# A change to a kernel

A Trainium2 kernel in raw Bass. Each change is traced through the code before it is run; then its result is given, and at the end why.

## The inputs

From the reference program:

~~~python
D_MODEL = 2048
BATCH = 1
SEQ = 256
DEPTH = 1
GLA_HEADS = 4
GLA_DK = D_MODEL // 2
GLA_DV = D_MODEL
GLA_HK = GLA_DK // GLA_HEADS
GLA_HV = GLA_DV // GLA_HEADS
GLA_RANK = 16
GLA_TAU = 16.0
GLA_CHUNK = 64
FOX_HEADS = 16
FOX_HD = D_MODEL // FOX_HEADS
FOX_BLOCK = 128
FOX_W = FOX_HEADS * FOX_HD
D_FF = 4 * D_MODEL
N_MOD = 6
EPS = 1e-6
IN_SIZES = (GLA_DK, GLA_DK, GLA_DV, GLA_DV, GLA_RANK,
            FOX_W, FOX_W, FOX_W, FOX_HEADS,
            D_MODEL, D_MODEL)
D_IN = 2 * GLA_DK + 2 * GLA_DV + GLA_RANK + 3 * FOX_W + FOX_HEADS + 2 * D_MODEL
kernel_name = "hybrid_gla_fox_adaln_block"
_drawn_inputs = setup_inputs
def setup_inputs(seed: int = 0) -> dict:
    key = jax.random.key(seed)
    ks = jax.random.split(key, 20)
    f32 = jnp.float32
    nrm = lambda k, shape, s: jax.random.normal(k, shape, f32) * s
    D = D_MODEL
    return {
        "x": nrm(ks[0], (BATCH, SEQ, D), 1.0),
        "c": nrm(ks[1], (BATCH, D), 1.0),
        "w_ada": nrm(ks[2], (DEPTH, D, N_MOD * D), 0.5 * D ** -0.5),
        "b_ada": nrm(ks[3], (DEPTH, N_MOD * D), 0.01),
        "g_norm1": 1.0 + nrm(ks[4], (DEPTH, D), 0.05),
        "w_in": nrm(ks[5], (DEPTH, D, D_IN), D ** -0.5),
        "w_gla_a_up": nrm(ks[6], (DEPTH, GLA_RANK, GLA_DK), GLA_RANK ** -0.5),
        "b_gla_a": 1.0 + nrm(ks[7], (DEPTH, GLA_DK), 0.5),
        "g_gla_out": 1.0 + nrm(ks[8], (DEPTH, GLA_HV), 0.05),
        "b_fox_f": 2.0 + nrm(ks[9], (DEPTH, FOX_HEADS), 1.0),
        "w_proj_gla": nrm(ks[10], (DEPTH, GLA_DV, D), GLA_DV ** -0.5),
        "w_proj_fox": nrm(ks[11], (DEPTH, FOX_W, D), FOX_W ** -0.5),
        "w_out": nrm(ks[12], (DEPTH, D, D), D ** -0.5),
        "g_norm2": 1.0 + nrm(ks[13], (DEPTH, D), 0.05),
        "w_ff1": nrm(ks[14], (DEPTH, D, D_FF), D ** -0.5),
        "w_ff2": nrm(ks[15], (DEPTH, D_FF, D), D_FF ** -0.5),
        "g_final": 1.0 + nrm(ks[16], (D,), 0.05),
    }
def setup_inputs(seed=0):
    import zlib
    import numpy as np
    out = dict(_drawn_inputs(seed))
    spreads = {}
    factors = {'b_ada': 3.465, 'g_norm1': 4.654, 'g_gla_out': 8.0, 'g_norm2': 8.0}
    for name, (base, spread) in spreads.items():
        noise = np.random.default_rng([zlib.crc32(name.encode()), seed]).standard_normal(out[name].shape)
        drawn = base * np.exp(spread * noise) if base else spread * noise
        out[name] = __import__('jax').numpy.asarray(drawn.astype(out[name].dtype))
    for name, factor in factors.items():
        out[name] = (out[name] * factor).astype(out[name].dtype)
    return out
~~~

## The kernel

This version passes the check below. Parts that the changes do not touch are left out, as marked.

~~~python
import concourse.bass as bass
from concourse import mybir
F32 = mybir.dt.float32
F32R = mybir.dt.float32r
ACT = mybir.ActivationFunctionType
ALU = mybir.AluOpType
AX_X = mybir.AxisListType.X
P = 128
D = 2048
S = 256
TT = S // P
KT = D // P
NB = 512
KU = 2
UG = KT // KU
LEAD = 3
# ... lines 17 to 21 left out
CH = 64
# ... lines 23 to 30 left out
HEAD = [("gg", 0), ("gv", 0), ("qk", 0)]
# ... lines 32 to 36 left out
NAME = HEAD + FOX + GLA + MIX + OUT + FF
SEC = {name: s for s, name in enumerate(NAME)}
TURN = {name: n for n, name in enumerate(name for name in NAME if name[0] in ("fq", "fk", "qk", "up"))}
G_FOX = UG * len(HEAD)
G_GLA = G_FOX + UG * len(FOX)
G_MIX = G_GLA + UG * len(GLA)
# ... lines 43 to 50 stand in the diff
_used = [0] * 6
for _s, _name in enumerate(NAME):
    BANKS[_name] = (2 * _s, 2 * _s + 1) if _s < 3 else (0, 1) if _s % 2 else (2, 3)
# ... lines 54 to 59 stand in the diff
MOD_AT = {}
def ride(ag, col, steps, mod):
    ADA_COL[ag] = col
    for mm, g in enumerate(steps):
        ADA_AT[g] = (ag, mm)
    MOD_AT[mod] = ag
for _it in range(4):
    _g = G_FOX + 24 * _it
    ride(8 + _it, 3 * D + _it * NB, [_g + u for u in (2, 5, 8, 11, 13, 15, 17, 19)], _g + 24)
# ... lines 69 to 75 left out
for _n in range(4):
    _g = G_OUT + 16 * _n
    ride(20 + _n, 5 * D + _n * NB, [_g + 2 * mm for mm in range(UG)], _g + 18)
POS_G, POS_A, STREAM = {}, {}, []
for _x in range(NG + LEAD):
    if _x < NG:
        POS_G[_x] = len(STREAM)
        STREAM.append(("g", _x))
    if _x - LEAD in ADA_AT:
        POS_A[ADA_AT[_x - LEAD]] = len(STREAM)
        STREAM.append(("a", ADA_AT[_x - LEAD]))
LANDED = []
# ... lines 88 to 94 stand in the diff
    offset = [base]
    def region(size):
        offset[0] += size
        assert offset[0] <= nc.sbuf_usable_end, (offset[0], nc.sbuf_usable_end)
        return offset[0] - size
    def at(name, shape, off, dt=F32):
        return nc.alloc_sbuf_tensor_at(name, shape, dt, offset=off)
# ... lines 102 to 109 left out
    hT = new("hT", [P, KT, 2, S], F32R)
    ro = region(KT * 2 * S * 4)
    obT = at("obT", [P, KT, 2, S], ro, F32R)
    small = at("small", [P, KT, CH], ro)
    shi = at("shi", [P, KT, CH], ro + 4096, F32R)
    slo = at("slo", [P, KT, CH], ro + 8192, F32R)
    r1 = region(KT * 2 * S * 4)
    oaT = at("oaT", [P, KT, 2, S], r1, F32R)
    x_in = at("x_in", [P, TT, D], r1)
    xT = at("xT", [P, KT, S], r1)
# ... lines 120 to 126 stand in the diff
    fs = at("fs", [P, 2, 3 * P], rm + 12288)
    qk_tok = at("qk_tok", [P, TT, NB], rm)
    mtok = at("mtok", [P, TT, D], rm)
    gate2 = at("gate2", [P, D], rm)
    gfin = at("gfin", [P, D], rm + 8192)
    gs = region(12288)
    gt = region(15360)
    gq, gk, gv, gg = ([at(n + "0", shape, r1 + 16384 + o)] + [at(n, shape, gs + o)] * 3
                      for n, shape, o in (("gq", [P, 2, S], 0), ("gk", [P, 2, S], 2048),
                                          ("gv", [P, TT, NB], 4096), ("gg", [P, TT, NB], 8192)))
    la = at("la", [P, TT, 2, NB], gs)
    fqk_tok = at("fqk_tok", [P, TT, NB], gs + 8192)
    qd = at("qd", [P, 2, S], gt)
    kd = at("kd", [P, 2, S], gt + 2048)
    ep = at("ep", [P, 2, S], gt + 4096)
    ki = at("ki", [P, 2, S], gt + 6144)
    qv1 = at("qv1", [P, 2, 2, CH], gt + 8192)
    qv2 = at("qv2", [P, 2, CH], gt + 9216)
# ... lines 145 to 150 stand in the diff
    ab = at("ab", [CH, S], gt + 7168)
    gl = at("gl", [RANK + 1, S], gt + 8192)
    nct = at("nct", [FH, S], gt + 7168)
    nch = at("nch", [FH, S], gt + 5120, F32R)
    ncl = at("ncl", [FH, S], gt + 6144, F32R)
    ones_r = at("ones_r", [2, P], gt + 4096, F32R)
    tri = at("tri", [P, P], gt + 9216)
    tri16 = at("tri16", [P, P], gt + 9728)
    fm = at("fm", [P, 3 * P], gt + 10240)
# ... lines 160 to 172 left out
    ones = new("ones", [P, P])
# ... lines 174 to 177 left out
    tmp = new("tmp", [P, NB])
    acc = new("acc", [P, 2, NB])
    bi = new("bi", [P, NB])
    gout = new("gout", [P, HV])
    modc = new("modc", [P, 4, KT])
    gcol = new("gcol", [P, 2, KT])
    cond = new("cond", [P, KT])
# ... lines 185 to 190 left out
    nst = new("nst", [P, 6, 2])
    nsq = new("nsq", [P, 4, TT])
    fst = new("fst", [P, 2, 6])
    ps = [nc.alloc_psum_tensor(f"ps{i}", [P, 512], F32) for i in range(8)]
# ... lines 195 to 199 left out
    s_bf = nc.alloc_semaphore("s_bf")
    s_bi = nc.alloc_semaphore("s_bi")
    s_rowcum = nc.alloc_semaphore("s_rowcum")
    s_xl = nc.alloc_semaphore("s_xl")
# ... lines 204 to 210 stand in the diff
    s_mask = nc.alloc_semaphore("s_mask")
    s_init = nc.alloc_semaphore("s_init")
    s_zero = nc.alloc_semaphore("s_zero")
    s_vt = nc.alloc_semaphore("s_vt")
    s_gcol = nc.alloc_semaphore("s_gcol")
# ... lines 216 to 218 left out
    s_nss = nc.alloc_semaphore("s_nss")
# ... lines 220 to 225 left out
    s_nms = nc.alloc_semaphore("s_nms")
    s_ny = nc.alloc_semaphore("s_ny")
    s_nr = nc.alloc_semaphore("s_nr")
    s_xna = nc.alloc_semaphore("s_xna")
    s_xnd = nc.alloc_semaphore("s_xnd")
    s_xt = nc.alloc_semaphore("s_xt")
    s_xte = nc.alloc_semaphore("s_xte")
    s_adp = nc.alloc_semaphore("s_adp")
    s_acol = nc.alloc_semaphore("s_acol")
    s_ap = nc.alloc_semaphore("s_ap")
    s_hh = nc.alloc_semaphore("s_hh")
    s_hl = nc.alloc_semaphore("s_hl")
    s_ada = nc.alloc_semaphore("s_ada")
    s_asum = nc.alloc_semaphore("s_asum")
    s_modmm = nc.alloc_semaphore("s_modmm")
    s_mod = nc.alloc_semaphore("s_mod")
# ... lines 242 to 298 left out
    w_ada_v = w_ada[0].rearrange("(p k) n -> p k n", k=KT)
# ... lines 300 to 322 left out
    def landed(pos):
        return LANDED[pos]
    def bank(name, h):
        return BANKS[name][h]
    def bank_done(eng, name, h):
        if h == 0:
            eng.wait_ge(s_bank, SEC[name] + 1)
        else:
# ... lines 331 to 353 stand in the diff
                    load_bias(what[0], ADA_COL[what[0]])
                if pos >= RING:
                    kind_, what_ = STREAM[pos - RING]
                    if kind_ == "g":
                        sp.wait_ge(s_lo, what_ + 1)
                    else:
                        sp.wait_ge(s_ada, what_[0] * (2 * UG) + 2 * what_[1] + 2)
                r = raw[pos % RING]
                if kind == "a":
                    ag, mm = what
                    sp.dma_start(r[:], w_ada_v[:, KU * mm:KU * mm + KU, ADA_COL[ag]:ADA_COL[ag] + NB]
                                 ).then_inc(s_raw[pos % RING], 16)
                else:
                    parts = source(what)
                    n = NB // len(parts)
                    for a, src in enumerate(parts):
# ... lines 370 to 384 stand in the diff
                    sp.dma_start(small[:, :, 32:32 + FH], w_in_v[:, :, C_FL:C_FL + FH]).then_inc(s_small, 16)
                load(pos)
            for h in range(2):
                half = slice(h * (D // 2), (h + 1) * (D // 2))
                for t, done in enumerate((s_yo, s_ya)):
                    sp.wait_ge(done, h + 1)
                    sp.dma_start(out_v[:, t, half], xl[:, t, half]).then_inc(s_out, 16)
# ... lines 392 to 397 stand in the diff
            nc.gpsimd.memset(neghalf[:], -0.5)
            nc.gpsimd.memset(mhi[:], BIG)
            nc.gpsimd.memset(mlo[:], -BIG)
            nc.gpsimd.memset(tri[:], 1.0)
# ... lines 402 to 418 left out
            def norm_pow(r):
                pool.wait_ge(s_nms, r + 1)
                nc.gpsimd.tensor_tensor(nst[:, 2, :], nst[:, 1, :], neghalf[:], ALU.pow).then_inc(s_ny, 1)
            def gla_pow(h):
                pool.wait_ge(s_gms, h + 1)
                nc.gpsimd.tensor_tensor(nst[:, 2, :], nst[:, 1, :], neghalf[:], ALU.pow).then_inc(s_gy, 1)
            def fold(ag):
                pool.wait_ge(s_ada, (ag + 1) * (2 * UG))
                nc.gpsimd.tensor_tensor(acc[:, 0, :], acc[:, 0, :], acc[:, 1, :], ALU.add).then_inc(s_asum, 1)
# ... lines 428 to 444 left out
        def _(act):
            act.dma_start(cond[:], c[0].rearrange("(p k) -> p k", k=KT)).then_inc(s_c, 16)
            act.dma_start(vrow[0:KT, :], g_norm1[0].rearrange("(k n) -> k n", n=P)).then_inc(s_vrow, 16)
            act.dma_start(vrow[KT:2 * KT, :], g_norm2[0].rearrange("(k n) -> k n", n=P)).then_inc(s_vrow, 16)
            act.wait_ge(s_c, 16)
            nc.scalar.activation(ctmp[:], cond[:], ACT.Exp, scale=-1.0).then_inc(s_ce, 1)
            act.wait_ge(s_x, 16)
# ... lines 452 to 460 stand in the diff
                if g >= NG:
                    return
                act.wait_ge(s_raw[POS_G[g] % RING], landed(POS_G[g]))
                if g >= WRING:
                    act.wait_ge(s_pe, g - WRING + 1)
                nc.scalar.activation(whi[g % WRING][:], raw[POS_G[g] % RING][:], ACT.Copy).then_inc(s_hi, 1)
            act.wait_ge(s_nr, 4)
            nc.scalar.activation(xn[:, 1, :], x_in[:, 1, :], ACT.Copy, scale=nst[:, 5, 1:2]).then_inc(s_xna, 1)
            act.wait_ge(s_xna, 1)
            for n in range(8):
                t, b = n // 4, n % 4
# ... lines 472 to 482 stand in the diff
                    nc.scalar.activation(dst(h), ps[bank(name, h)][:], func, scale=scale
                                         ).then_inc(s_bk[bank(name, h)], 1)
            tok = lambda t_: lambda h: t_[:, h, :]
            def stage(name, dst):
                for t in range(TT):
                    bank_done(act, name, t)
                    nc.scalar.activation(dst[:, t, :], ps[bank(name, t)][:], ACT.Copy).then_inc(s_stage, 1)
# ... lines 490 to 530 left out
            def small_hi():
                act.wait_ge(s_small, 32)
                act.wait_ge(s_zero, 1)
                nc.scalar.activation(shi[:], small[:], ACT.Copy).then_inc(s_shi, 1)
# ... lines 535 to 551 left out
            def decay_evac():
                for b in range(4):
                    act.wait_ge(s_bt, b + 1)
                    nc.scalar.activation(bT[:, 2 * b:2 * b + 2, :],
                                         ps[4 + b][:].rearrange("p (a n) -> p a n", a=2),
                                         ACT.Copy).then_inc(s_btd, 1)
# ... lines 558 to 568 left out
            def fox_turned(n):
# ... lines 570 to 572 left out
                nc.scalar.activation(pT[:], ps[5][:, 0:3 * P], ACT.Copy).then_inc(s_ptc, 1)
# ... lines 574 to 591 left out
            def gla_attn(h):
# ... lines 593 to 597 left out
                for p0, p1, c0, c1 in ((0, CH, 0, 3 * P), (CH, P, CH, 2 * P), (CH, P, 2 * P + CH, 3 * P)):
                    nc.scalar.activation(amf[p0:p1, c0:c1], a3[p0:p1, c0:c1], ACT.Copy).then_inc(s_at, 1)
            def gla_squares(h):
# ... lines 601 to 603 left out
                for t in range(TT):
                    nc.scalar.activation(ot[:, t, :], ps[5 + t][:], ACT.Square,
                                         accum_out=nst[:, 0, t:t + 1]).then_inc(s_ss, 1)
# ... lines 607 to 613 left out
            def gla_heads(it, u):
                if it == 1:
                    gla_head(0, u - 12)
                else:
# ... lines 618 to 624 stand in the diff
                if g == UNIT[("gv", 0), UG - 1] + 1:
                    take(("gv", 0), tok(gv[0]), ACT.Copy)
            for it in range(4):
                for u in range(24):
                    hi(G_FOX + 24 * it + u + LEAD)
# ... lines 630 to 672 left out
            def merged_hi(b, t):
                act.wait_ge(s_mtt, 2 * b + t + 1)
                nc.scalar.activation(hT[:, 4 * b:4 * b + 4, 0, t * P:t * P + P],
                                     ps[4 + t][:].rearrange("p (k n) -> p k n", k=4),
                                     ACT.Copy).then_inc(s_cvh, 1)
            for it in range(4):
                for u in range(32):
# ... lines 680 to 688 left out
                    if it == 1 and u in (2, 9, 16, 23):
                        act.wait_ge(s_oa, 16)
                        t, half = (u - 2) // 14, (u - 2) // 7 % 2 * (D // 2)
                        act.dma_start(xl[:, t, half:half + D // 2], x_v[:, t, half:half + D // 2]).then_inc(s_xl, 16)
# ... lines 693 to 695 left out
            def part_squares(r, n, x2, squares):
                for t in range(TT):
                    act.wait_ge(s_x2, x2 + t + 1)
                    act.wait_ge(s_nss, 2 + 8 * (r - 1) + 2 * n + t)
                    nc.scalar.activation(squares, xl[:, t, n * NB:(n + 1) * NB], ACT.Square,
                                         accum_out=nsq[:, n, t:t + 1]).then_inc(s_nss, 1)
            def x2_evac(n):
                for t in range(TT):
                    act.wait_ge(s_xt, 8 + 2 * n + t + 1)
                    nc.scalar.activation(xT[:, 4 * n:4 * n + 4, t * P:t * P + P],
                                         ps[4 + t][:].rearrange("p (k n) -> p k n", k=4),
                                         ACT.Copy).then_inc(s_xte, 1)
# ... lines 708 to 721 left out
            for k in range(KT):
                act.wait_ge(s_ap, KT + k + 1)
                nc.scalar.activation(obT[:, k, 0, :], xT[:, k, :], ACT.Identity,
                                     bias=modc[:, 2, k:k + 1]).then_inc(s_hh, 1)
# ... lines 726 to 731 left out
            def ff_hi(n):
                b = n % 4
                for t in range(TT):
                    act.wait_ge(s_turn, TT * TURN["up", n] + t + 1)
                    nc.scalar.activation(oaT[:, 4 * b:4 * b + 4, 0, t * P:t * P + P],
                                         ps[bank(("up", n), t)][:].rearrange("p (k n) -> p k n", k=4),
                                         ACT.Copy).then_inc(s_acth, 1)
# ... lines 739 to 748 left out
            act.wait_ge(s_nr, 12)
            act.wait_ge(s_xg, 4)
            for h in range(2):
                half = slice(h * (D // 2), (h + 1) * (D // 2))
                nc.scalar.activation(xl[:, 1, half], xl[:, 1, half], ACT.Copy,
                                     scale=nst[:, 5, 1:2]).then_inc(s_ya, 1)
        @block.vector
        def _(dve):
            V = nc.vector
            dve.wait_ge(s_ce, 1)
            V.tensor_scalar(ctm2[:], ctmp[:], 1.0, None, ALU.add).then_inc(s_cd, 1)
# ... lines 760 to 762 left out
            V.tensor_tensor(cond[:], cond[:], ctmp[:], ALU.mult).then_inc(s_cond, 1)
            dve.wait_ge(s_vt, 1)
            V.tensor_copy(gcol[:], ps[3][:, 0:2 * KT].rearrange("p (a k) -> p a k", a=2)).then_inc(s_gcol, 1)
            dve.wait_ge(s_cond, 1)
            def norm_mean(count, s_in, out_sem, n):
                dve.wait_ge(s_in, count)
                V.tensor_scalar(nst[:, 1, :], nst[:, 0, :], 1.0 / n, EPS, ALU.mult, ALU.add).then_inc(out_sem, 1)
            def newton(s_seed, count, s_own, before):
                y, t1, t2, r_ = (nst[:, n, :] for n in (2, 3, 4, 5))
                dve.wait_ge(s_seed, count)
                V.tensor_tensor(t1, y, y, ALU.mult).then_inc(s_own, 1)
                dve.wait_ge(s_own, before + 1)
                V.tensor_tensor(t2, t1, nst[:, 1, :], ALU.mult).then_inc(s_own, 1)
                dve.wait_ge(s_own, before + 2)
                V.tensor_scalar(t1, t2, -0.5, 1.5, ALU.mult, ALU.add).then_inc(s_own, 1)
                dve.wait_ge(s_own, before + 3)
                V.tensor_tensor(r_, y, t1, ALU.mult).then_inc(s_own, 1)
                dve.wait_ge(s_own, before + 4)
            def part_sums(r):
# ... lines 782 to 850 stand in the diff
                ag, mm = ADA_AT[g]
# ... lines 852 to 858 stand in the diff
                for h in range(2):
                    k = 2 * mm + h
                    if k == 1:
                        i = V.tensor_scalar(acc[:, h, :], raw[pos % RING][:, h, :], cond[:, k:k + 1], None, ALU.mult)
                    else:
                        i = V.scalar_tensor_tensor(acc[:, h, :], raw[pos % RING][:, h, :], cond[:, k:k + 1],
                                                   bi[:] if k == 0 else acc[:, h, :], ALU.mult, ALU.add)
                    i.then_inc(s_ada, 1)
            def mod(g):
                if g not in MOD_AT:
                    return
                ag = MOD_AT[g]
                dve.wait_ge(s_modmm, ag + 1)
                if ag < 16:
                    c0 = (ag % 4) * 4 + (2 * KT if ag < 12 else 3 * KT)
                    flat = modc[:].rearrange("p a k -> p (a k)")
# ... lines 875 to 878 left out
                i.then_inc(s_mod, 1)
            f = slice(32, 32 + FH)
            def small_lo():
                dve.wait_ge(s_shi, 1)
                V.tensor_tensor(slo[:], small[:], shi[:].bitcast(F32), ALU.subtract).then_inc(s_slo, 1)
            def small_join():
# ... lines 885 to 887 left out
                V.tensor_tensor(sm[:], ps[4][0:CH, 0:S], tsm[:], ALU.add).then_inc(s_smd, 1)
# ... lines 889 to 892 left out
                V.tensor_scalar(sm[f, :], sm[f, :], bf[f, 0:1], None, ALU.add).then_inc(s_fz, 1)
# ... lines 894 to 899 left out
            def log_sigmoids():
                dve.wait_ge(s_fa, 3)
                dve.wait_ge(s_fz, 2)
                V.tensor_tensor(zm[f, :], zm[f, :], ab[f, :], ALU.subtract).then_inc(s_lf, 1)
                dve.wait_ge(s_aza, 6)
                dve.wait_ge(s_azd, 4)
                V.tensor_tensor(la[:], lm[:], la[:], ALU.subtract).then_inc(s_la, 1)
# ... lines 907 to 909 left out
            def forget_cums():
# ... lines 911 to 913 left out
                V.tensor_scalar(nct[:], ps[6][0:FH, 0:S], -1.0, None, ALU.mult).then_inc(s_fcd, 1)
# ... lines 915 to 919 left out
                V.tensor_tensor(ncl[:], nct[:], nch[:].bitcast(F32), ALU.subtract).then_inc(s_fcd, 1)
            halves = (slice(0, P), slice(P, 3 * P))
            def fox_scores(n):
                dve.wait_ge(s_qk, n + 1)
                for b, sl in enumerate(halves):
                    V.scalar_tensor_tensor(fs[:, n % 2, sl], ps[4][:, sl], cumc[:, b, n:n + 1],
                                           fm[:, sl], ALU.add, ALU.add).then_inc(s_S, 1)
# ... lines 927 to 933 left out
            def fox_out(n):
                dve.wait_ge(s_pv, n + 1)
                o = ps[6][:, 0:S]
                V.tensor_scalar(obT[:, n, 0, :], o, 1.0, None, ALU.mult).then_inc(s_ob, 1)
                dve.wait_ge(s_ob, n * 2 + 1)
                V.tensor_tensor(obT[:, n, 1, :], o, obT[:, n, 0, :].bitcast(F32), ALU.subtract).then_inc(s_ob, 1)
# ... lines 940 to 948 left out
            def gla_decays(h):
# ... lines 950 to 953 left out
                V.tensor_tensor(kd[:].rearrange("p a (c t) -> p (a c) t", t=CH),
                                b4[:, :, CH - 1:CH].broadcast_to([P, 2 * NC, CH]), b4,
                                ALU.subtract).then_inc(s_bh, 1)
            def gla_decayed(h):
# ... lines 958 to 960 left out
                V.tensor_tensor(qd[:], gq[h][:], ep[:], ALU.mult).then_inc(s_qd, 1)
                V.tensor_tensor(ki[:], gk[h][:], ki[:], ALU.mult).then_inc(s_qd, 1)
                V.tensor_tensor(kd[:], gk[h][:], kd[:], ALU.mult).then_inc(s_qd, 1)
# ... lines 964 to 970 left out
                V.tensor_tensor(qv2[:], qv1[:, :, 1, :], last_[:, :, 1, :].broadcast_to([P, 2, CH]),
                                ALU.mult).then_inc(s_qd, 1)
# ... lines 973 to 978 left out
            def gla_out(h):
# ... lines 980 to 983 left out
                for t in range(TT):
                    V.scalar_tensor_tensor(ot[:, t, :], ps[5 + t][:], nst[:, 5, t:t + 1], gout[:],
                                           ALU.mult, ALU.mult).then_inc(s_ot, 1)
                for t in range(TT):
                    dve.wait_ge(s_ot, h * 4 + (t + 1))
                    V.tensor_tensor(ot[:, t, :], ot[:, t, :], gg[h][:, t, :], ALU.mult).then_inc(s_ot, 1)
            def gla_split(h, t):
# ... lines 991 to 993 left out
                V.tensor_scalar(top, o, 1.0, None, ALU.mult).then_inc(s_oa, 1)
                dve.wait_ge(s_oa, h * 4 + (2 * t + 1))
                V.tensor_tensor(oaT[:, h * 4:h * 4 + 4, 1, t * P:t * P + P], o, top.bitcast(F32),
                                ALU.subtract).then_inc(s_oa, 1)
            def gla_head(h, u):
# ... lines 999 to 1004 left out
                if u == 9:
                    norm_mean(h * 2 + 2, s_ss, s_gms, HV)
# ... lines 1007 to 1010 left out
            def gla_heads(it, u):
                if it == 1:
                    gla_head(0, u - 12)
                else:
# ... lines 1015 to 1021 stand in the diff
                    g = G_FOX + 24 * it + u
                    lo(g + LEAD)
                    mod(g)
                    if it:
# ... lines 1026 to 1049 left out
            def gated(what, it):
# ... lines 1051 to 1053 left out
                for t in range(TT):
# ... lines 1055 to 1057 left out
                    V.tensor_tensor(dst, ps[bank(name, t)][:], gz[:, t, :], ALU.mult).then_inc(s_bk[bank(name, t)], 1)
                if what == "oa":
                    for t in range(TT):
                        dve.wait_ge(s_bk[bank(name, t)], emptied(name))
                        V.tensor_tensor(mtok[:, t, cols], mtok[:, t, cols], mt[:, t, :], ALU.add).then_inc(s_m, 1)
            def merged_lo(b, t):
                dve.wait_ge(s_cvh, 2 * b + t + 1)
                V.tensor_tensor(hT[:, 4 * b:4 * b + 4, 1, t * P:t * P + P],
                                ps[4 + t][:].rearrange("p (k n) -> p k n", k=4),
                                hT[:, 4 * b:4 * b + 4, 0, t * P:t * P + P].bitcast(F32),
                                ALU.subtract).then_inc(s_cvl, 1)
# ... lines 1069 to 1083 left out
            def residual(name, gate, n):
# ... lines 1085 to 1090 left out
                for t in range(TT):
                    dve.wait_ge(s_bk[bank(name, t)], emptied(name))
                    V.tensor_tensor(xl[:, t, cols], xl[:, t, cols], rt[:, t, :], ALU.add).then_inc(s_x2, 1)
            V.scalar_tensor_tensor(gcol[:, 1, :], modc[:, 3, :], 1.0, gcol[:, 1, :],
                                   ALU.add, ALU.mult).then_inc(s_acol, 1)
# ... lines 1096 to 1105 left out
                    residual(("out", u // 8 - 1), gate1, u // 8 - 1)
                ada(g)
            residual(("out", 3), gate1, 3)
            part_sums(1)
            newton(s_ny, 2, s_nr, 4)
# ... lines 1111 to 1117 stand in the diff
                        dve.wait_ge(s_xte, 14 if k == 0 else 16)
                    V.scalar_tensor_tensor(xT[:, k, :], xT[:, k, :], gcol[:, 1, k:k + 1], ps[6][:, 0:S],
                                           ALU.mult, ALU.mult).then_inc(s_ap, 1)
                if k > 0:
                    dve.wait_ge(s_hh, KT + k)
                    V.scalar_tensor_tensor(obT[:, k - 1, 1, :], xT[:, k - 1, :], modc[:, 2, k - 1:k],
                                           obT[:, k - 1, 0, :].bitcast(F32), ALU.add,
                                           ALU.subtract).then_inc(s_hl, 1)
            def ff_sq(n):
                for t in range(TT):
                    dve.wait_ge(s_stage, TT * TURN["up", n] + t + 1)
                    V.tensor_tensor(t5[:, t, :], t5[:, t, :], t5[:, t, :], ALU.mult).then_inc(s_act, 1)
# ... lines 1130 to 1137 left out
            def final_gain(n):
                dve.wait_ge(s_gfin, 16)
                dve.wait_ge(s_nss, 10 + 2 * n + 2)
                cols = slice(n * NB, (n + 1) * NB)
                V.tensor_tensor(xl[:, :, cols], xl[:, :, cols],
                                gfin[:, cols].unsqueeze(1).broadcast_to([P, TT, NB]), ALU.mult).then_inc(s_xg, 1)
# ... lines 1144 to 1164 left out
            for h in range(2):
                half = slice(h * (D // 2), (h + 1) * (D // 2))
                V.tensor_scalar(xl[:, 0, half], xl[:, 0, half], nst[:, 5, 0:1], None, ALU.mult).then_inc(s_yo, 1)
        @block.tensor
        def _(pe):
            T = nc.tensor
            def mod(g):
                if g not in MOD_AT:
                    return
                ag = MOD_AT[g]
                pe.wait_ge(s_asum, ag - ADA0 + 1)
                pe.wait_ge(s_mod, ag)
# ... lines 1177 to 1183 left out
                i.then_inc(s_modmm, 1)
            def norm_turn(n):
                t, b = n // 4, n % 4
                pe.wait_ge(s_xna if t else s_xnd, 1)
                if n >= 4:
                    pe.wait_ge(s_xte, n - 3)
                for k in range(4):
                    i = T.transpose(ps[b][:, k * P:k * P + P],
                                    xn[:, t, (4 * b + k) * P:(4 * b + k + 1) * P], ident[:])
                i.then_inc(s_xt, 1)
            def x2_turn(n):
                for t in range(TT):
                    pe.wait_ge(s_x2, 2 * n + t + 1)
                    pe.wait_ge(s_xte, 8 + (2 * (n - 1) + t + 1 if n else 0))
                    for k in range(4):
# ... lines 1199 to 1221 stand in the diff
            def turn(name, src):
                for t in range(TT):
                    if name[0] == "up":
                        pe.wait_ge(s_act, TT * name[1] + t + 1)
                    else:
                        pe.wait_ge(s_stage, TT * TURN[name] + t + 1)
                    for k in range(4):
                        i = T.transpose(ps[bank(name, t)][:, k * P:k * P + P], src[:, t, k * P:k * P + P], ident[:])
                    i.then_inc(s_turn, 1)
            def token_unit(name, u, src, ready=None):
# ... lines 1232 to 1234 left out
                for t in range(TT):
                    if u == 0:
                        bank_free(name, t)
                    for k in range(KU):
                        kt = KU * u + k
# ... lines 1240 to 1251 left out
            T.transpose(ps[3][:, 0:2 * KT], vrow[:], ident[0:2 * KT, 0:2 * KT]).then_inc(s_vt, 1)
            pe.wait_ge(s_cond, 1)
            def row_unit(g):
                name, u = UNITS[g]
# ... lines 1256 to 1279 stand in the diff
                    pe.wait_ge(s_bk[bank(("qk", 0), h)], emptied(("qk", 0)))
                pe.wait_ge(s_slo, 1)
                for k in range(KT):
                    T.matmul(ps[4][0:CH, :], shi[:, k, :], hT[:, k, :, :], start=(k == 0), stop=False,
                             skip_group_check=True)
                    i = T.matmul(ps[4][0:CH, 0:S], slo[:, k, :], hT[:, k, 0, :], start=False, stop=(k == KT - 1),
                                 skip_group_check=True)
                i.then_inc(s_smm, 1)
            def decay_logits():
# ... lines 1289 to 1291 left out
                pe.wait_ge(s_mod, ADA0)
# ... lines 1293 to 1304 left out
            def forget_sums():
# ... lines 1306 to 1312 left out
                T.matmul(ps[6][0:FH, P:S], lft[:, 1, :], tri[:], start=False, stop=True).then_inc(s_fc, 1)
# ... lines 1314 to 1350 left out
            def fox_pv(n):
# ... lines 1352 to 1361 left out
                T.matmul(ps[6][:, P:S], fv[:, 1, v], pT[:, 2 * P:3 * P], start=False, stop=True).then_inc(s_pv, 1)
# ... lines 1363 to 1372 left out
            def gla_scores(h):
# ... lines 1374 to 1379 left out
                for cc in range(NC):
                    r0 = (cc % 2) * CH
                    for q_ in range(cc, NC):
                        c0 = q_ * CH if cc < 2 else 3 * P - 4 * CH + q_ * CH
# ... lines 1384 to 1390 left out
            def gla_values(h):
# ... lines 1392 to 1398 left out
                T.matmul(ps[6][:], am[:, 2, :], gv[h][:, 1, :], start=False, stop=True).then_inc(s_go, 1)
# ... lines 1400 to 1491 left out
            for u in range(32):
# ... lines 1493 to 1497 left out
                ready = (lambda kt: pe.wait_ge(s_cvl, 2 * (kt // 4) + 2)) if u < 8 else None
# ... lines 1499 to 1507 left out
            for it in range(4):
                for u in range(64):
# ... lines 1510 to 1512 left out
                    if u < 32:
                        ready = (lambda kt: pe.wait_ge(s_hl, KT + kt + 1)) if it == 0 and u < 8 else None
# ... lines 1515 to 1536 left out
~~~

## The check

Each version is built for the chip and then run in the instruction-level simulator with its race detector on. The run must end, and the outputs must be finite and agree with the reference within bounds. A version can fail by a data race, a semaphore race, a deadlock, NaN or inf, wrong values, a read of memory that it has not written, or a refusal by the build. The simulator fills memory that was never written with NaN and refuses most reads of bytes that still belong to an earlier tile. The race detector takes semaphore waits and drains, with what follows from them, as order. Queue order serves between TensorE's matmuls and transposes, except in the row-tile case below; on another engine it does not order a compute instruction's write after an earlier compute instruction's read, whatever the distance. It also counts as data races, when nothing orders them, two engines on one PSUM bank and 32-partition quadrant, reads included; two matmuls from different row tiles of one tiling mode into one bank and quadrant; and two Pool instructions in which different Q7 cores both read or both write the same 16 partitions, the cores being counted from each operand's start partition. A wait on an engine's compute instruction covers its earlier compute instructions. Most reads of SBUF or PSUM bytes last written under another tensor's name are refused, padding included.

## Change 1, to the kernel above

~~~diff
--- before.py
+++ after.py
@@ -43,8 +43,8 @@
 G_OUT = G_MIX + UG * len(MIX)
 G_FF = G_OUT + UG * len(OUT)
 NG = G_FF + UG * len(FF)
-ROW_G = 6
-UNITS = [(name, 2 * c + k) for c in range(4) for name in HEAD for k in range(2)]
+ROW_G = 12
+UNITS = [(name, 4 * c + k) for c in range(2) for name in HEAD for k in range(4)]
 UNITS += [(name, u) for name in NAME[len(HEAD):] for u in range(UG)]
 UNIT = {what: g for g, what in enumerate(UNITS)}
 BANKS, USE = {}, {}
@@ -54,6 +54,14 @@
     for _b in BANKS[_name]:
         _used[_b] += 1
     USE[_name] = _used[BANKS[_name][0]]
+FIRST = 4
+PIECES = FIRST * KT
+FULL = (0, 3, 6, 9, 12, 14, 15)
+LAST_PE = 13
+def pieces_pe(p):
+    return sum(m % KT not in FULL for m in range(p + 1))
+W_LOAD = (1, 4, 6, 9, 12, 14, 17, 20, 22, 25, 28)
+W_RUN = (2, 5, 7, 10, 13, 15, 18, 21, 23, 26, 29, 31)
 ADA0 = 8
 ADA_COL = {}
 ADA_AT = {}
@@ -88,7 +96,6 @@
 for _pos, (_kind, _what) in enumerate(STREAM):
     _loads = 2 if _kind == "g" and UNITS[_what][0][0] == "qk" else 1
     LANDED.append((LANDED[_pos - RING] if _pos >= RING else 0) + 16 * _loads)
-ODD_PE = (0, 1, 2, 4, 5, 6)
 def build(nc, x, c, w_ada, b_ada, g_norm1, w_in, w_gla_a_up, b_gla_a, g_gla_out, b_fox_f,
           w_proj_gla, w_proj_fox, w_out, g_norm2, w_ff1, w_ff2, g_final, out):
     base = (nc.sbuf_base + 31) // 32 * 32
@@ -120,7 +127,7 @@
     ncrow = at("ncrow", [2, FH, S], r1, F32R)
     xn = at("xn", [P, TT, D], r1 + 16384)
     rm = region(KT * S * 4)
-    first = [at(f"first{i}", [P, KU, NB], (rm if i < 4 else ro) + 4096 * i) for i in range(UG)]
+    first = [at(f"first{i}", [P, 2 * NB], (rm if i < 4 else ro) + 4096 * i) for i in range(8)]
     fq = at("fq", [P, 4, S], rm)
     fk = at("fk", [P, 4, S], rm + 4096)
     fv = at("fv", [P, TT, NB], rm + 8192)
@@ -145,6 +152,8 @@
     ot = at("ot", [P, TT, NB], gt + 9728)
     am = at("am", [P, 3, P], gt + 13824)
     wup = at("wup", [RANK + 1, 2, NB], gt)
+    acch = at("acch", [P, 2, 2 * NB], gt)
+    bih = at("bih", [P, 2 * NB], gs + 4096)
     tsm = at("tsm", [CH, S], gt + 4096)
     sm = at("sm", [CH, S], gt + 5120)
     zm = at("zm", [CH, S], gt + 6144)
@@ -204,7 +213,9 @@
     s_gfin = nc.alloc_semaphore("s_gfin")
     s_out = nc.alloc_semaphore("s_out")
     s_small = nc.alloc_semaphore("s_small")
-    s_fraw = [nc.alloc_semaphore(f"s_fraw{i}") for i in range(UG)]
+    s_fraw = [nc.alloc_semaphore(f"s_fraw{i}") for i in range(8)]
+    s_bih = nc.alloc_semaphore("s_bih")
+    s_row = nc.alloc_semaphore("s_row")
     s_raw = [nc.alloc_semaphore(f"s_raw{i}") for i in range(RING)]
     s_ident = nc.alloc_semaphore("s_ident")
     s_ones = nc.alloc_semaphore("s_ones")
@@ -331,23 +342,24 @@
             eng.wait_ge(s_pe, UNIT[name, UG - 1] + 1)
     def emptied(name):
         return USE[name]
-    def ada_pe(n, mm):
-        return n * len(ODD_PE) + sum(m <= mm for m in ODD_PE)
     with nc.Block() as block:
         @block.sync
         def _(sp):
             def load_bias(ag, col):
-                if ag:
+                if ag > ADA0:
                     sp.wait_ge(s_ada, ag * (2 * UG) - (2 * UG - 2))
                 sp.dma_start(bi[0:1, :], b_ada[0:1, col:col + NB]).then_inc(s_bi, 16)
-            def load_first(n, mm):
-                col = n // 2 * NB + (0 if n % 2 else D)
-                if mm == 0:
-                    load_bias(n, col)
-                if n:
-                    sp.wait_ge(s_ada, (n - 1) * (2 * UG) + 2 * mm + 2)
-                    sp.wait_ge(s_adp, ada_pe(n - 1, mm))
-                sp.dma_start(first[mm][:], w_ada_v[:, KU * mm:KU * mm + KU, col:col + NB]).then_inc(s_fraw[mm], 16)
+            def load_first(p):
+                n, k = p // KT, p % KT
+                col = n // 2 * 2 * NB + (0 if n % 2 else D)
+                if k == 0:
+                    if n:
+                        sp.wait_ge(s_ada, 2 * (p - KT + 1))
+                    sp.dma_start(bih[0:1, :], b_ada[0:1, col:col + 2 * NB]).then_inc(s_bih, 16)
+                if p >= 8:
+                    sp.wait_ge(s_ada, 2 * (p - 8 + 1))
+                    sp.wait_ge(s_adp, pieces_pe(p - 8))
+                sp.dma_start(first[p % 8][:], w_ada_v[:, k, col:col + 2 * NB]).then_inc(s_fraw[p % 8], 16)
             def load(pos):
                 kind, what = STREAM[pos]
                 if kind == "a" and what[1] == 0:
@@ -370,15 +382,13 @@
                         sp.dma_start(r[:, :, a * n:a * n + n], src).then_inc(s_raw[pos % RING], 16)
             sp.dma_start(x_in[:], x_v).then_inc(s_x, 16)
             sp.wait_ge(s_init, 1)
-            for n in range(ADA0):
-                for mm in range(UG):
-                    load_first(n, mm)
-                    idx = UG * (n % 2) + mm
-                    if n >= 2 and idx in (1, 3, 5, 7, 10):
-                        load(ROW_G * (n // 2 - 1) + 1 + (1, 3, 5, 7, 10).index(idx))
-                    if idx == 14:
-                        load(ROW_G * (n // 2))
-            for pos in range(ROW_G * 3 + 1, len(STREAM)):
+            for p in range(PIECES):
+                load_first(p)
+                if p == 2 * KT - 2:
+                    load(0)
+                if p - 2 * KT in W_LOAD:
+                    load(1 + W_LOAD.index(p - 2 * KT))
+            for pos in range(ROW_G, len(STREAM)):
                 if pos == G_FOX:
                     sp.wait_ge(s_zero, 1)
                     sp.dma_start(small[:, :, 0:RANK], w_in_v[:, :, C_LOW:C_LOW + RANK]).then_inc(s_small, 16)
@@ -392,6 +402,7 @@
             sp.wait_ge(s_out, 16 * 2 * TT)
         @block.gpsimd
         def _(pool):
+            nc.gpsimd.memset(bih[:], 0.0)
             nc.gpsimd.memset(bi[:], 0.0).then_inc(s_init, 1)
             nc.gpsimd.memset(ident[:], 0.0)
             nc.gpsimd.memset(ones[:], 1.0).then_inc(s_ones, 1)
@@ -452,9 +463,13 @@
             for t in range(TT):
                 nc.scalar.activation(xn[:, t, :], x_in[:, t, :], ACT.Square,
                                      accum_out=nst[:, 0, t:t + 1]).then_inc(s_nss, 1)
+            def row_first(n):
+                act.wait_ge(s_adp, pieces_pe(n * KT + LAST_PE))
+                if n:
+                    act.wait_ge(s_modmm, 2 * n)
+                nc.scalar.activation(tmp[0:1, :], ps[6][0:1, :], ACT.Copy).then_inc(s_row, 1)
             def norm1_hi(i):
-                for k in range(4):
-                    kt = i * 4 + k
+                for kt in range(8 * i, 8 * i + 8):
                     act.wait_ge(s_ap, kt + 1)
                     nc.scalar.activation(hT[:, kt, 0, :], xT[:, kt, :], ACT.Copy).then_inc(s_hh, 1)
             def hi(g):
@@ -472,11 +487,20 @@
                 act.wait_ge(s_xt, n + 1)
                 nc.scalar.activation(xT[:, 4 * b:4 * b + 4, t * P:t * P + P],
                                      ps[b][:].rearrange("p (k n) -> p k n", k=4), ACT.Copy).then_inc(s_xte, 1)
-            for i in range(ADA0 // 2):
-                for k in range(ROW_G if i < 3 else LEAD):
-                    hi(ROW_G * i + k)
-                    if k == 0:
-                        norm1_hi(i)
+                if n == 1:
+                    row_first(0)
+            row_first(1)
+            hi(0)
+            norm1_hi(0)
+            for k in range(1, ROW_G):
+                if k == 6:
+                    row_first(2)
+                hi(k)
+            row_first(3)
+            hi(ROW_G)
+            norm1_hi(1)
+            hi(ROW_G + 1)
+            hi(ROW_G + 2)
             def take(name, dst, func, scale=1.0):
                 for h in range(2):
                     bank_done(act, name, h)
@@ -618,7 +642,7 @@
                     if it == 2:
                         gla_head(0, u + 12)
                     gla_head(it - 1, u - 3)
-            for g in range(ROW_G * 3, G_FOX):
+            for g in range(ROW_G, G_FOX):
                 hi(g + LEAD)
                 if g == UNIT[("gg", 0), UG - 1] + 1:
                     take(("gg", 0), tok(gg[0]), ACT.Silu)
@@ -782,69 +806,70 @@
                 dve.wait_ge(s_nss, 2 + 8 * r)
                 V.tensor_reduce(nst[:, 0, :], nsq[:].rearrange("p n t -> p t n"), AX_X, ALU.add).then_inc(s_nsum, 1)
                 norm_mean(r, s_nsum, s_nms, D)
-            def ada_first(n, mm):
-                dve.wait_ge(s_fraw[mm], 16 * (n + 1))
-                if mm == 0:
-                    dve.wait_ge(s_bi, n * 16 + 16)
+            def ada_first(p):
+                n, k = p // KT, p % KT
+                dve.wait_ge(s_fraw[p % 8], 16 * (p // 8 + 1))
+                if k == 0:
+                    dve.wait_ge(s_bih, n * 16 + 16)
                     if n > 1:
-                        dve.wait_ge(s_modmm, n - 1)
+                        dve.wait_ge(s_modmm, 2 * n - 2)
                 else:
-                    dve.wait_ge(s_ada, n * (2 * UG) + 2 * mm)
-                i = V.scalar_tensor_tensor(acc[:, n % 2, :], first[mm][:, 0, :], cond[:, 2 * mm:2 * mm + 1],
-                                           bi[:] if mm == 0 else acc[:, n % 2, :], ALU.mult, ALU.add)
-                if mm in ODD_PE:
-                    i.then_inc(s_ada, 2)
-                    return
-                i.then_inc(s_ada, 1)
-                dve.wait_ge(s_ada, n * (2 * UG) + 2 * mm + 1)
-                V.scalar_tensor_tensor(acc[:, n % 2, :], first[mm][:, 1, :], cond[:, 2 * mm + 1:2 * mm + 2],
-                                       acc[:, n % 2, :], ALU.mult, ALU.add).then_inc(s_ada, 1)
+                    dve.wait_ge(s_ada, 2 * p)
+                c = slice(0 if k in FULL else NB, 2 * NB)
+                V.scalar_tensor_tensor(acch[:, n % 2, c], first[p % 8][:, c], cond[:, k:k + 1],
+                                       bih[:] if k == 0 else acch[:, n % 2, c], ALU.mult, ALU.add).then_inc(s_ada, 2)
             def mod_first(n):
-                dve.wait_ge(s_modmm, n + 1)
-                c0 = n // 2 * 4 + (0 if n % 2 else KT)
+                dve.wait_ge(s_modmm, 2 * n + 2)
+                c0 = n // 2 * 8 + (0 if n % 2 else KT)
                 flat = modc[:].rearrange("p a k -> p (a k)")
-                V.tensor_scalar(flat[:, c0:c0 + 4], ps[6 + n % 2][:, 0:4], 1.0, None, ALU.mult).then_inc(s_mod, 1)
+                V.tensor_scalar(flat[:, c0:c0 + 8], ps[7][:, n % 2 * 8:n % 2 * 8 + 8], 1.0, None, ALU.mult
+                                ).then_inc(s_mod, 2)
             def norm1(i):
                 mod_first(2 * i + 1)
-                blk = slice(i * 4, i * 4 + 4)
-                dve.wait_ge(s_mod, i * 2 + 2)
+                blk = slice(i * 8, i * 8 + 8)
+                dve.wait_ge(s_mod, i * 4 + 4)
                 V.scalar_tensor_tensor(gcol[:, 0, blk], modc[:, 1, blk], 1.0, gcol[:, 0, blk],
                                        ALU.add, ALU.mult).then_inc(s_acol, 1)
                 dve.wait_ge(s_acol, i + 1)
                 dve.wait_ge(s_xte, 8)
-                for kt in range(4 * i, 4 * i + 4):
-                    V.tensor_scalar(xT[:, kt, :], xT[:, kt, :], gcol[:, 0, kt:kt + 1], modc[:, 0, kt:kt + 1],
-                                    ALU.mult, ALU.add).then_inc(s_ap, 1)
-                for kt in range(4 * i, 4 * i + 4):
-                    dve.wait_ge(s_hh, kt + 1)
-                    V.tensor_tensor(hT[:, kt, 1, :], xT[:, kt, :], hT[:, kt, 0, :].bitcast(F32),
-                                    ALU.subtract).then_inc(s_hl, 1)
+                for j in range(10):
+                    kt = 8 * i + j
+                    if j < 8:
+                        V.tensor_scalar(xT[:, kt, :], xT[:, kt, :], gcol[:, 0, kt:kt + 1], modc[:, 0, kt:kt + 1],
+                                        ALU.mult, ALU.add).then_inc(s_ap, 1)
+                    if j > 1:
+                        kt -= 2
+                        dve.wait_ge(s_hh, kt + 1)
+                        V.tensor_tensor(hT[:, kt, 1, :], xT[:, kt, :], hT[:, kt, 0, :].bitcast(F32),
+                                        ALU.subtract).then_inc(s_hl, 1)
             def lo(g):
                 if g >= NG:
                     return
                 dve.wait_ge(s_hi, g + 1)
                 V.tensor_tensor(wlo[g % WRING][:], raw[POS_G[g] % RING][:], whi[g % WRING][:].bitcast(F32),
                                 ALU.subtract).then_inc(s_lo, 1)
-            for i in range(ADA0 // 2):
-                for idx in range(2 * UG):
-                    par, mm = idx // UG, idx % UG
-                    ada_first(2 * i + par, mm)
-                    if i == 0 and idx == 6:
-                        norm_mean(2, s_nss, s_nms, D)
-                    if i == 0 and idx == 8:
-                        newton(s_ny, 1, s_nr, 0)
-                        V.tensor_scalar(xn[:, 0, :], x_in[:, 0, :], nst[:, 5, 0:1], None, ALU.mult).then_inc(s_xnd, 1)
-                    if i and idx == 0:
-                        lo(ROW_G * (i - 1))
-                        norm1(i - 1)
-                    if i and idx in (1, 3, 5, 7, 10):
-                        lo(ROW_G * (i - 1) + 1 + (1, 3, 5, 7, 10).index(idx))
-                    if idx == 9:
-                        mod_first(2 * i)
-            lo(ROW_G * 3)
-            norm1(ADA0 // 2 - 1)
-            lo(ROW_G * 3 + 1)
-            lo(ROW_G * 3 + 2)
+            for p in range(2 * KT):
+                ada_first(p)
+                if p == 5:
+                    norm_mean(2, s_nss, s_nms, D)
+                if p == 8:
+                    newton(s_ny, 1, s_nr, 0)
+                    V.tensor_scalar(xn[:, 0, :], x_in[:, 0, :], nst[:, 5, 0:1], None, ALU.mult).then_inc(s_xnd, 1)
+                if p == 18:
+                    mod_first(0)
+            lo(0)
+            for idx in range(2 * KT):
+                ada_first(2 * KT + idx)
+                if idx == 0:
+                    norm1(0)
+                if idx in W_LOAD:
+                    lo(1 + W_LOAD.index(idx))
+                if idx == 18:
+                    mod_first(2)
+            lo(ROW_G)
+            norm1(1)
+            lo(ROW_G + 1)
+            lo(ROW_G + 2)
             def ada(g):
                 if g not in ADA_AT:
                     return
@@ -852,7 +877,7 @@
                 pos = POS_A[ag, mm]
                 dve.wait_ge(s_raw[pos % RING], landed(pos))
                 if mm == 0:
-                    dve.wait_ge(s_bi, ag * 16 + 16)
+                    dve.wait_ge(s_bi, (ag - ADA0) * 16 + 16)
                     dve.wait_ge(s_modmm, ag)
                 else:
                     dve.wait_ge(s_ada, ag * (2 * UG) + 2 * mm)
@@ -1015,7 +1040,7 @@
                     if it == 2:
                         gla_head(0, u + 12)
                     gla_head(it - 1, u - 3)
-            for g in range(ROW_G * 3, G_FOX):
+            for g in range(ROW_G, G_FOX):
                 lo(g + LEAD)
             for it in range(4):
                 for u in range(24):
@@ -1111,7 +1136,7 @@
             for t in range(TT):
                 V.tensor_scalar(rdiag[:, t, :], ident[:], nst[:, 5, t:t + 1], None, ALU.mult).then_inc(s_rd, 1)
             dve.wait_ge(s_rrow, 1)
-            dve.wait_ge(s_acol, 5)
+            dve.wait_ge(s_acol, 3)
             for k in range(KT + 1):
                 if k < KT:
                     if k == 0 or k == 12:
@@ -1199,23 +1224,30 @@
                         i = T.transpose(ps[4 + t][:, k * P:k * P + P],
                                         xl[:, t, (4 * n + k) * P:(4 * n + k + 1) * P], ident[:])
                     i.then_inc(s_xt, 1)
-            def ada_first(n, mm):
-                if mm not in ODD_PE:
+            def ada_first(p):
+                n, k = p // KT, p % KT
+                if k in FULL:
                     return
-                pe.wait_ge(s_fraw[mm], 16 * (n + 1))
-                if mm == 0 and n > 1:
-                    pe.wait_ge(s_mod, n - 1)
+                pe.wait_ge(s_fraw[p % 8], 16 * (p // 8 + 1))
+                if k == 1 and n:
+                    pe.wait_ge(s_row, n)
+                T.matmul(ps[6][0:1, :], cond[:, k:k + 1], first[p % 8][:, 0:NB],
+                         start=(k == 1), stop=(k == LAST_PE)).then_inc(s_adp, 1)
+            def cols_first(n):
+                pe.wait_ge(s_row, n + 1)
+                if n > 1:
+                    pe.wait_ge(s_mod, 2 * n - 2)
                 for j in range(4):
-                    i = T.matmul(ps[6 + n % 2][:, j:j + 1], first[mm][:, 1, j * P:j * P + P],
-                                 cond[:, 2 * mm + 1:2 * mm + 2], start=(mm == 0 and j == 0), stop=False,
-                                 skip_group_check=True)
-                i.then_inc(s_adp, 1)
+                    c = n % 2 * 8 + j
+                    T.matmul(ps[7][:, c:c + 1], tmp[0:1, j * P:j * P + P], ones[0:1, 0:1],
+                             start=(j == 0), stop=False, skip_group_check=True)
             def sum_first(n):
-                pe.wait_ge(s_ada, (n + 1) * (2 * UG))
-                for j in range(4):
-                    i = T.matmul(ps[6 + n % 2][:, j:j + 1], acc[:, n % 2, j * P:j * P + P], ones[:, 0:1],
-                                 start=False, stop=(j == 3), skip_group_check=True)
-                i.then_inc(s_modmm, 1)
+                pe.wait_ge(s_ada, 2 * KT * (n + 1))
+                for j in range(8):
+                    c = n % 2 * 8 + j
+                    i = T.matmul(ps[7][:, c:c + 1], acch[:, n % 2, j * P:j * P + P], ones[:, 0:1],
+                                 start=False, stop=(j == 7), skip_group_check=True)
+                i.then_inc(s_modmm, 2)
             def bank_free(name, h):
                 if USE[name] > 1:
                     pe.wait_ge(s_bk[bank(name, h)], USE[name] - 1)
@@ -1256,24 +1288,19 @@
                 if g == 0:
                     pe.wait_ge(s_xte, 8)
                 token_unit(name, u, hT, lambda kt: pe.wait_ge(s_hl, kt + 1))
-            for i in range(ADA0 // 2):
-                for idx in range(2 * UG):
-                    par, mm = idx // UG, idx % UG
-                    ada_first(2 * i + par, mm)
-                    if mm == 7:
-                        sum_first(2 * i + par)
-                    if i == 0 and idx >= 10:
-                        if idx == 10:
-                            pe.wait_ge(s_gcol, 1)
-                        norm_turn(idx - 10)
-                    if i and idx in (1, 3, 5, 7, 10):
-                        row_unit(ROW_G * (i - 1) + (1, 3, 5, 7, 10).index(idx))
-                if i == 0:
-                    norm_turn(6)
-                    norm_turn(7)
-                else:
-                    row_unit(ROW_G * (i - 1) + 5)
-            for g in range(ROW_G * 3, G_FOX):
+            for p in range(PIECES):
+                n, k = p // KT, p % KT
+                ada_first(p)
+                if k == 15:
+                    cols_first(n)
+                    sum_first(n)
+                if p == 11:
+                    pe.wait_ge(s_gcol, 1)
+                if n < 2 and p >= 11 and (p - 11) % 2 == 0 and p < 27:
+                    norm_turn((p - 11) // 2)
+                if p - 2 * KT in W_RUN:
+                    row_unit(W_RUN.index(p - 2 * KT))
+            for g in range(ROW_G, G_FOX):
                 row_unit(g)
             def small_cols():
                 for h in range(2):
~~~

### Trace

1. Hunks, in order.
- Constants: ROW_G 6→12; UNITS becomes 2 chunks × 3 names × 4 units.
- New PIECES=64, FULL, LAST_PE, `pieces_pe`, W_LOAD, W_RUN; ODD_PE removed.
- `first` reshaped to [P, 1024], same bytes. New `acch` (gt, 8192 B), `bih` (gs+4096, 4096 B), semaphores s_bih, s_row.
- SP: `load_first(p)`, bias loads, load schedule.
- Pool: memset of `bih`.
- ACT: `row_first` (ps[6] to `tmp`), `norm1_hi` by 8, new order.
- DVE: `ada_first(p)`, `mod_first` on ps[7], `norm1` interleaved, new order; s_bi counts shifted; s_acol 5→3.
- PE: row matmuls on ps[6], `cols_first`, `sum_first` on ps[7], new loop.

2. Arithmetic of the split. Pieces outside FULL are k = 1,2,4,5,7,8,10,11,13, nine per n. For these PE computes row `cond[:,k].T @ first[:,0:NB]` and DVE takes only NB:2NB; for FULL k, DVE takes all 1024 columns. Each product is counted once. k=0 is in FULL, so `bih` seeds all 1024 columns. `bih` is zero except row 0, so the ones-sum adds the bias once. Columns: n even reads D + n//2·1024 and goes to flat KT + n//2·8; n odd reads n//2·1024 and goes to flat n//2·8. These are scale and shift, with block j in column kt = 8i+j. Values agree.

3. PSUM bits. `T.matmul(ps[6][0:1, :], ...)` starts at k==1 and stops at 13, which is LAST_PE. In ps[7], `cols_first` starts at j==0, clearing the bank's bits in all four quadrants (M=128); j=1..3 find clear bits and overwrite. `sum_first` j=0..3 then add and j=4..7 overwrite. Clearing keeps data, so the other parity's 8 columns survive, as the Trainium skill's PSUM page says.

4. Can PE write ps[7] while DVE reads it? `cols_first(n)` waits s_mod ≥ 2n-2, which is only `mod_first(n-2)`.
- n=1: `mod_first(0)` sits after piece 18. `cols_first(1)` needs s_row 2, so row_first(1), so s_adp 18, so the p=29 matmul, so load 29, which waits s_ada ≥ 2·22, piece 21. That increment follows `mod_first(0)` on DVE and a wait covers earlier instructions.
- n=2: `mod_first(1)` follows piece 32; load 45 waits for piece 37.
- n=3: `mod_first(2)` follows piece 50; load 61 waits for piece 53.

All three are ordered by the chain through `load_first`, not by the direct wait.

5. ps[6]: ACT reads after s_adp ≥ 9(n+1); PE's next k==1 waits s_row ≥ n. `tmp` is rewritten only after s_modmm ≥ 2n, set after `cols_first(n-1)` and `sum_first(n-1)`. PE reads `tmp` after s_row ≥ n+1. Only row 0 is written and only row 0 read. The matmul K=1, M=128, N=1 is legal; all K=1 matmuls use row tile 0, so no two row tiles of one mode meet among them.

6. DMA slots. Load p waits s_ada ≥ 2(p-7), DVE done with p-8, and s_adp ≥ pieces_pe(p-8), PE done with it. s_fraw[p%8] expects 16(p//8+1), one DMA in flight per slot. `bih`: load n waits s_ada ≥ 2(p-15), the piece k=0 of n-1, its only reader. The Pool memset of `bih` comes before the `bi` memset whose s_init SP awaits, so the rows it zeroes are also ordered before DVE's read through s_bih.

7. `acch`: each piece waits s_ada ≥ 2p for its predecessor. n=2 waits s_modmm 2, n=3 waits 4, the sums that read the same half. `sum_first` waits 32(n+1). Totals: s_ada 128, s_mod 8, s_modmm 8, matching the later `ag·16`, `wait_ge(s_mod, ADA0)` and `wait_ge(s_modmm, ag)` at ag=8. s_bi starts from zero at ag=8 with `(ag - ADA0) * 16 + 16`.

8. norm1(i): gcol waits s_mod 4i+4. gcol's initial copy reaches it through PE's s_gcol wait at p=11 and s_modmm. j=0..9: subtract at j handles kt=8i+j-2, after s_hh ≥ kt+1, whose ACT copy waited s_ap. Last: j=9 gives 8i+7. s_acol: two here, one before MIX's end, giving the printed 3.

9. Deadlock, early part. norm_turn runs at p = 11,13,…,25, eight of them. At p=15 PE waits row_first(0); ACT does it after evacuation 1, and norm_turn(1) was issued at p=13. xn[:,0] comes at DVE p=8, whose seeds depend only on ACT squares and Pool. row_first(1) needs p=29, after norm_turn(7) at 25. hi(0) needs load(0), issued after load 30. lo(0) and then piece 32 follow. No cycle.

10. Second part. ACT runs hi(1..5), row_first(2), hi(6..11), row_first(3). row_first(2) needs PE idx 13; by then PE has only row units 0..3, needing lo(3) at DVE idx 6. Load 45 needs piece 37 and loads up to 5. DVE's lo(6), idx 14, waits hi(6), after row_first(2): reachable. `sum_first(2)` at idx 15 needs piece 47, after lo(6): fine. row_first(3) needs idx 29: row 9 (idx 26) needs lo(9) at idx 22; load 61 needs piece 53. lo(11) at idx 28 needs hi(11), before row_first(3). hi(g)'s s_pe wait: with as few as two W slots, hi(11) needs row 9, at idx 26. WRING and RING are left out, but two slots suffice in these orders.

11. Tail. W_LOAD has 11 entries, loads 1..11; W_RUN has 12, rows 0..11; loops resume at 12. lo(12), norm1(1), lo(13), lo(14) match ACT's hi(12), norm1_hi(1), hi(13), hi(14). Rows 0..11 use kt 0..7, available from norm1(0); row 12 waits s_hl ≥ 9. `take` of gg fires at g=15 (UNIT is 15), gv at 20 (UNIT 19); both are after the hi's PE needs.

12. Overlaid bytes. `acch` spans gt..gt+8192, ending before gl, tri and fm. Do early writers sit there? `ones_r` shares bytes with `tsm`, which is filled from PE's small product later, so an early fill would not survive; sm, zm, ab follow that product too. `la` follows the decay logits, which wait s_mod ADA0. The `wup` load is in left-out lines; if it were issued at the start it would meet `acch`. SP's and ACT's printed openings do not hold it. That stays open without evidence against.

13. Weighing. No printed line shows a cycle, race or wrong count. The riskiest access is ps[7] written by `cols_first(n)` beside `mod_first(n-1)`, closed by `sp.wait_ge(s_ada, 2 * (p - 8 + 1))`. The unseen `wup` load is the residual risk. The forecast is a pass.

Verdict before the run: it passes the check (chance of passing: 77 in 100).

### Result

The version passed the check.

## Why change 1 passed

A near version deadlocked:

~~~text
DeadlockException: Deadlock detected!
simulate(): machine quiescent with 47 timeline(s) still parked — deadlock:
  core 0 I-1917: parked on SemWait { wait: SyncWait { sync_type: semaphore, id: 183, ant_name: Some("s_fcd"), wait_mode: sem_ge_imm, wait_value: Some(4), wait_reg: None }, receive_overhead_ns: 8 }
  core 0 I-1981: parked on SemWait { wait: SyncWait { sync_type: semaphore, id: 148, ant_name: Some("s_xt"), wait_mode: sem_ge_imm, wait_value: Some(3), wait_reg: None }, receive_overhead_ns: 8 }
[cut]
~~~

From that version to this one:

~~~diff
--- before.py
+++ after.py
@@ -488,5 +488,5 @@
                 nc.scalar.activation(xT[:, 4 * b:4 * b + 4, t * P:t * P + P],
                                      ps[b][:].rearrange("p (k n) -> p k n", k=4), ACT.Copy).then_inc(s_xte, 1)
-                if n == 3:
+                if n == 1:
                     row_first(0)
             row_first(1)
@@ -1137,5 +1137,5 @@
                 V.tensor_scalar(rdiag[:, t, :], ident[:], nst[:, 5, t:t + 1], None, ALU.mult).then_inc(s_rd, 1)
             dve.wait_ge(s_rrow, 1)
-            dve.wait_ge(s_acol, 5)
+            dve.wait_ge(s_acol, 3)
             for k in range(KT + 1):
                 if k < KT:
~~~

The delicate place is the first row handed from PE through ACT. At piece 15 PE runs `cols_first(0)`, whose `pe.wait_ge(s_row, n + 1)` stops it at 1, before `norm_turn(2)` on the same queue. ACT raises `s_row` in `row_first(0)`. With `if n == 1:`, that call follows evacuations 0 and 1, which need only `norm_turn(0)` and `norm_turn(1)`, issued at pieces 11 and 13. The row itself needs the piece 13 matmul, also earlier, so ACT can reach it.

In the near version the call stood at `n == 3`. ACT then waits at n = 2 on `act.wait_ge(s_xt, n + 1)`, which is 3, and that is `norm_turn(2)`, behind the wait on `s_row`. The message prints exactly `s_xt` with value 3; reading the engine of I-1981 as ACT is likely, since the message names no engine. The rule is from the code: two in-order queues, each waiting for something behind the other's wait. The `s_fcd` wait is likely only downstream.

The near version also had `dve.wait_ge(s_acol, 5)`, against three printed increments: two in `norm1`, one for `gcol[:, 1, :]`. It would likely hang too, later; not run alone.

On a chip. No chip run of this version is shown, and a pass in the simulator leaves that open.

The trace in hindsight. Step 9 decided it, setting `norm_turn(1)` at 13 before the p=15 wait; step 13 ranked another place riskiest.
Step 7, "each piece waits s_ada ≥ 2p": that wait is in the `else`, so pieces with k == 0 skip it; they start the other half of `acch` and, for n > 1, wait on `s_modmm`. No race follows.
Step 8, "one before MIX's end": the printed increment stands after `residual`, before the `out` calls; the count of three holds.
Step 9, "seeds depend only on ACT squares and Pool": DVE's own `norm_mean` at p == 5 is also needed, as Pool waits for `s_nms`. No cycle follows.
Step 11, "fires at g=15": the test is UNIT + 1, so 16.
Step 12 rested on left-out lines for `wup`, `ones_r` and the order of `sm`, `zm`, `ab` and `la`, and step 10 on unseen ring sizes; the pass settles these in the simulator.

To carry over. When a hand-off between two engines is moved among other paired steps, check at its wait which later steps of the waiting queue the other engine needs before it signals. When a loop has fewer trips, recount every later absolute wait on its semaphore.
